# A change to a kernel

A Trainium2 kernel in raw Bass. Each change is traced through the code before it is run; then its result is given, and at the end why.

## The inputs

From the reference program:

~~~python
D_MODEL = 1024
BATCH = 1
SEQ = 256
DEPTH = 1
RET_WIDTH = D_MODEL
RET_HEADS = 8
RET_HEAD_DIM = RET_WIDTH // RET_HEADS
RET_CHUNK = 128
ROPE_BASE = 10000.0
LRU_WIDTH = D_MODEL
LRU_BLOCKS = 8
LRU_BLOCK_DIM = LRU_WIDTH // LRU_BLOCKS
LRU_C = 8.0
CONV_WIDTH = 4
MIX_WIDTH = RET_WIDTH + LRU_WIDTH
IN_SPLITS = (RET_WIDTH, 2 * RET_WIDTH, 3 * RET_WIDTH, 4 * RET_WIDTH, 4 * RET_WIDTH + LRU_WIDTH)
IN_WIDTH = 4 * RET_WIDTH + 2 * LRU_WIDTH
NORM_EPS = 1e-6
D_MIX = D_MODEL
HEAD_DIM = 64
ATTN_WIDTH = D_MIX // 2
CONV_WIDTH_2 = D_MIX // 4
POOL_WIDTH = D_MIX - ATTN_WIDTH - CONV_WIDTH_2
N_ATTN_HEADS = ATTN_WIDTH // HEAD_DIM
POOL_WINDOWS = (2, 4, 8, 16)
N_POOL_GROUPS = len(POOL_WINDOWS)
POOL_GROUP = POOL_WIDTH // N_POOL_GROUPS
CONV_K = 3
MOBA_BLOCK = 256
MOBA_TOP_K = 3
NUM_BUCKETS = 32
MAX_DISTANCE = 1024
D_FF = ((8 * D_MODEL // 3 + 255) // 256) * 256
IN_COLS = 3 * ATTN_WIDTH + 3 * CONV_WIDTH_2 + POOL_WIDTH
DEEPNORM_ALPHA = (2.0 * DEPTH) ** 0.25
def setup_inputs(seed=0):
    out = dict(first_inputs(seed))
    for name, value in second_inputs(seed + 1).items():
        if name != "x":
            out[name + "_2"] = value
    for name, value in third_inputs(seed + 2).items():
        if name != "x":
            out[name + "_3"] = value
    return out
def setup_inputs(seed=0):
    import zlib
    import numpy as np
    out = dict(_drawn_inputs(seed))
    spreads = {}
    factors = {'conv_b': 3.721,
     'gate_a_b': 8.0,
     'gate_x_b': 8.0,
     'mem_norm_3': 8.0,
     'ffn1_norm_3': 5.315,
     'xattn_norm_3': 8.0,
     'ffn2_norm_3': 5.523,
     'rwkv_w1_3': 8.0,
     'rwkv_w2_3': 8.0,
     'rwkv_a0_3': 6.872,
     'rwkv_k_k_3': 8.0,
     'rwkv_k_a_3': 5.341,
     'rwkv_ln_w_3': 6.423,
     'rwkv_ln_b_3': 8.0,
     'gmlp_v_norm_3': 33.467,
     'gmlp_b_s_3': 5.336}
    for name, (base, spread) in spreads.items():
        noise = np.random.default_rng([zlib.crc32(name.encode()), seed]).standard_normal(out[name].shape)
        drawn = base * np.exp(spread * noise) if base else spread * noise
        out[name] = __import__('jax').numpy.asarray(drawn.astype(out[name].dtype))
    for name, factor in factors.items():
        out[name] = (out[name] * factor).astype(out[name].dtype)
    return out
~~~

## The kernel

This version passes the check below. Parts that the changes do not touch are left out, as marked.

~~~python
import math
from contextlib import ExitStack
import numpy as np
import concourse.bass as bass
from concourse import mybir
F32 = mybir.dt.float32
ALU = mybir.AluOpType
ACT = mybir.ActivationFunctionType
AX = mybir.AxisListType
P = 128
T = 256
C = 1024
KB = C // P
# ... lines 14 to 16 left out
FF = 2816
FFI = FF // 256
# ... lines 19 to 30 left out
    unit, bank, out = 0, 0, {}
    for name, np_, nd in stages:
        out[name] = (unit, bank)
        unit, bank = unit + np_ + nd, bank + np_
# ... lines 35 to 131 left out
        self.S = Sems(nc, ctx)
# ... lines 133 to 139 left out
        self.rstd = sb("rstd", [P, 512])
# ... lines 141 to 145 left out
        self.big = sb("work", [P, NWORK + 1, KB, T])
        self.work = [self.big[:, i] for i in range(NWORK)]
        self.sq = self.big[:, NWORK]
        self.small = sb("small", [P, 256])
        self.xg = self.work[6]
# ... lines 151 to 157 left out
        self.ps = ctx.enter_context(nc.psum_tensor("ps", [P, 8, 512], F32))
    def p(self, name, j=0, n=1):
        return self.par[:, PCOL[name] + j:PCOL[name] + j + n]
    def c(self, name):
        a, b = CCOL[name]
        return self.con[:, a:b]
# ... lines 164 to 223 left out
def norm_units(c, pe, name, k):
    n0, q0 = PLAN[name]
    if name == "l0_ffn1":
        pe.wait_ge(c.S["fast_read"], FAST_G["mem_v"] + 3)
# ... lines 228 to 230 left out
    pe.wait_ge(c.S["xn_ready"], 8 * NK[k] + 8)
def d_unit(c, pe, n, x2, first, last, j=None, before={}):
    c.wait_loaded(pe, n, j)
    w = c.ring[:, n % UNITS, :].rearrange("p (k n) -> p k n", k=2)
    for m in range(KB):
        if m in before:
            before[m]()
        for k in range(2):
            mm = c.nc.tensor.matmul(c.ps[:, 4 + m // 2, (m % 2) * T:(m % 2) * T + T],
                                    w[:, k, m * P:m * P + P], x2(k),
                                    start=first and k == 0 and m % 2 == 0, stop=last and k == 1,
                                    skip_group_check=True)
        if last and m in (1, 3, 5):
# ... lines 244 to 258 left out
def rms_scalar(c, act, k, r):
    for b in range(4):
        act.wait_ge(c.S["h_ready"], 4 * r + b + 1)
# ... lines 262 to 264 left out
def squares(c, k, b, src):
    c.nc.scalar.activation(c.sq[:, 2 * b:2 * b + 2, :], src[:, 2 * b:2 * b + 2, :], ACT.Square)\
        .then_inc(c.S["sq_ready"], 1)
def gains(c, k, b):
    for m in (2 * b, 2 * b + 1):
        c.nc.scalar.activation(c.xg[:, m, :], c.h[:, m, :], ACT.Copy, scale=c.p(*NORM_GAIN[NORMS[k]](m)))\
            .then_inc(c.S["xg_ready"], 1)
def rms_root(c, act, k):
    act.wait_ge(c.S["mean_sq_ready"], k + 1)
    c.nc.scalar.activation(c.std[:, 0:T], c.ps[:, 4, 0:T], ACT.Sqrt, bias=c.eps[:, 0:1])\
        .then_inc(c.S["std_ready"], 1)
def lone_root(c, act, k):
    act.wait_ge(c.S["mean_sq_ready"], k + 1)
    c.nc.scalar.activation(c.small[:, 232:234], c.ps[:, 4, 0:2], ACT.Sqrt, bias=c.eps[:, 0:1])\
        .then_inc(c.S["std_ready"], 1)
def lone_recip(c, dve, k):
    dve.wait_ge(c.S["std_ready"], k + 1)
    c.nc.vector.reciprocal(c.small[:, 234:236], c.small[:, 232:234]).then_inc(c.S["rstd_ready"], 1)
    dve.wait_ge(c.S["rstd_spread"], 1 if NORMS[k] == "l0_mix" else 2)
    return c.ps[:, 4, T:2 * T]
def lone_tensor(c, pe, k):
    mm = c.nc.tensor.matmul
    for b in range(KB):
        pe.wait_ge(c.S["sq_ready"], 4 * k + b // 2 + 1)
        for n in range(2):
            ins = mm(c.ps[:, 4, n:n + 1], c.sq[:, b, n * P:n * P + P], c.c("mean_c")[:, 0:1],
                     start=b == 0 and n == 0, stop=b == KB - 1, skip_group_check=True)
    ins.then_inc(c.S["mean_sq_ready"], 1)
    pe.wait_ge(c.S["rstd_ready"], k + 1)
    for n in range(2):
# ... lines 295 to 311 stand in the diff
        return
    dve.wait_ge(c.S["sq_ready"], 4 * k + b + 1)
    if b > 1:
        dve.wait_ge(c.S["sq_added"], folded(k) - folds(k) + b - 1)
    c.nc.vector.tensor_tensor(c.sq[:, 0:2, :], c.sq[:, 0:2, :], c.sq[:, 2 * b:2 * b + 2, :], ALU.add)\
        .then_inc(c.S["sq_added"], 1)
def gain_blocks(c, b, gain, src):
    for m in (2 * b, 2 * b + 1):
        c.nc.vector.tensor_scalar(c.xg[:, m, :], src[:, m, :], c.p(*gain(m)), None, ALU.mult)\
            .then_inc(c.S["xg_ready"], 1)
def rms_recip(c, dve, k):
    dve.wait_ge(c.S["std_ready"], k + 1)
    c.nc.vector.reciprocal(c.rstd[:, 0:T], c.std[:, 0:T]).then_inc(c.S["rstd_ready"], 1)
    dve.wait_ge(c.S["rstd_ready"], k + 1)
def rms_vector(c, dve, name, out):
    rms_recip(c, dve, NK[name])
    dve.wait_ge(c.S["xg_ready"], 8 * GAINED.index(name) + 8)
    for b in range(KB):
        c.nc.vector.tensor_tensor(out[:, b, :], c.xg[:, b, :], c.rstd[:, 0:T], ALU.mult)\
            .then_inc(c.S["xn_ready"], 1)
def rms_vector_gain(c, dve, k, gain, out, src):
    rms_recip(c, dve, k)
    for b in range(KB):
        c.nc.vector.scalar_tensor_tensor(out=out[:, b, :], in0=src[:, b, :], scalar=c.p(*gain(b)),
                                         in1=c.rstd[:, 0:T], op0=ALU.mult, op1=ALU.mult)\
            .then_inc(c.S["xn_ready"], 1)
def rescaled(c, dve, name, u, out):
    n0, q0 = PLAN[name]
    c.wait_done(dve, n0 + u)
    rstd = c.rstd[:, 0:T].rearrange("p (a t) -> p a t", a=1).to_broadcast([P, 2, T])
    c.read(c.nc.vector.tensor_tensor(out, c.bank(q0 + u).rearrange("p (m t) -> p m t", m=2), rstd, ALU.mult),
           q0 + u)
def wait_bank(c, dve, name, n, b):
    if b < 3:
        dve.wait_ge(c.S["bank_complete"], 3 * DPROJ.index(name) + b + 1)
    else:
        c.wait_done(dve, n)
AFTER = {"b1_out": "b1_out", "l0_ffn1": "l0_mix", "rw_out": "l0_x", "l0_xo": "l0_ffn2", "l0_ffn2": "l1_ffn1",
         "l1_ffn1": "l1_mix", "gm_out": "l1_x", "l1_xo": "l1_ffn2", "l1_ffn2": "final"}
def add_residual(c, dve, name, n, scale):
    r, k = RESID.index(name), NK[AFTER[name]]
    for b in range(4):
        wait_bank(c, dve, name, n, b)
        c.nc.vector.scalar_tensor_tensor(
            out=c.h[:, 2 * b:2 * b + 2, :], in0=c.ps[:, 4 + b, :].rearrange("p (m t) -> p m t", m=2),
            scalar=scale, in1=c.h[:, 2 * b:2 * b + 2, :], op0=ALU.mult, op1=ALU.add)\
            .then_inc(c.S["h_ready"], 1)
# ... lines 359 to 362 left out
FAST_ORDER = ["b1_fast", "mem_k", "b2_ffn", "mem_v", "l0_ffn1", "l0_x", "l0_ffn2", "l1_ffn1", "gm", "l1_x", "l1_ffn2"]
PREPS = 3
def fast_counts():
    unit_of, first_out, out = [], {}, 0
    first_unit_of = {}
    for name in FAST_ORDER:
# ... lines 369 to 372 left out
        elif name == "b2_ffn":
            start, units, outs = PLAN[name][0], 3 * FFI, 2 * FFI + 4
# ... lines 375 to 377 left out
            start, units, outs = PLAN[name + "q"][0] + 2, 6, 6
        else:
            start, units, outs = PLAN[name][0] + 2, 3 * FFI - 2, 2 * (FFI - 1) + 4
        first_unit_of[name], first_out[name] = len(unit_of), out
        unit_of += range(start, start + units)
# ... lines 383 to 388 stand in the diff
    return spread_count(2 * i + 2) - 16
def tiles(z):
    return 2 if z < FAST_Z["mem_k"] else PREPS
def early_tile(c, z):
    if z % 2:
        flat = c.work[4][:, :, :].rearrange("p a b -> p (a b)")[:, 0:1536]
# ... lines 395 to 409 left out
def prepare_weights(c, pool, name, part=slice(None)):
    S, v = c.S, c.nc.gpsimd
    i = FAST_ORDER.index(name)
    end = FAST_Z[FAST_ORDER[i + 1]] if i + 1 < len(FAST_ORDER) else len(FAST_UNIT)
    for z in range(FAST_Z[name], end)[part]:
# ... lines 415 to 425 left out
def fast_base(g):
    if g < FAST_G["mem_k"]:
        return 2 * (g % 2)
    if any(0 <= g - FAST_G[name] < 4 for name in ("mem_k", "mem_v")):
        return 2 - 2 * (g % 2)
    return 4 + 2 * (g % 2)
# ... lines 432 to 438 stand in the diff
    left = {"p1": lambda k: w[:, k, 0, 0, :], "p2": lambda k: w[:, k, 1, 0, :], "p4": lambda k: w[:, k, 1, 1, :],
            "p7": lambda k: w[:, k, 0, 1, :], "p5": lambda k: s[:, 0, k, :], "p6": lambda k: s[:, 1, k, :],
            "p3": lambda k: s[:, 2, k, :]}
    right = {"p1": lambda k: xs(k, 0, 0), "p2": lambda k: xs(k, 1, 0), "p3": lambda k: xs(k, 1, 1),
             "p5": lambda k: ts(k, 0), "p7": lambda k: ts(k, 1), "p6": lambda k: ts(k, 2), "p4": lambda k: ts(k, 3)}
    for b, group in enumerate((("p1", "p2", "p6", "p3"), ("p5", "p7", "p4"))):
        if b and between:
            between()
        for i, p in enumerate(group):
            if p == "p6" and before_t:
                before_t()
            for j, k in enumerate(pairs):
# ... lines 451 to 459 stand in the diff
def ffn_view(c, i):
    return (c.work[i // 4][:, 2 * (i % 4):2 * (i % 4) + 2, :].rearrange("p j t -> p (j t)"),
            c.work[3 + i // 4][:, 2 * (i % 4):2 * (i % 4) + 2, :].rearrange("p j t -> p (j t)"))
def fast_tensor(c, pe, name, f):
    S = c.S
# ... lines 465 to 468 left out
    x, xt = (c.h, c.work[6]) if name == "b2_ffn" else (c.xn, c.work[7])
    xt = xt[:, :, :].rearrange("p a b -> p (a b)").rearrange("p (s k t) -> p s k t", s=4, k=4)
    g = FAST_G[name]
    def free(g):
        if g >= 2:
            pe.wait_ge(S["fast_read"], g - 1)
    for u in range(plain, 2 * FFI):
# ... lines 476 to 483 left out
    hid = [ffn_view(c, i) for i in range(FFI)]
    def h_x(k, j, t):
        return hid[k % FFI][0][:, j * T + t * P:j * T + t * P + P]
    def h_t(k, m):
        return hid[k % FFI][1][:, m * P:m * P + P]
    for u in range(FFI):
        n, z = n0 + 2 * FFI + u, FAST_Z[name] + 2 * FFI - plain + u
        pe.wait_ge(S["fw_ready"], 4 * z + 4)
        at = 4 * u
        while at < 4 * u + 4:
            np_ = at // FFI
            pairs = range(at, min(4 * u + 4, FFI * np_ + FFI))
            if at % FFI == 0:
                free(g)
# ... lines 498 to 504 stand in the diff
            at = pairs[-1] + 1
        ins.then_inc(S[f"unit_done{n % UNITS}"], 1)
def copy_first(c, act, g):
    act.wait_ge(c.S["fast_bank0"], g + 1)
    c.nc.scalar.activation(first_product(c, g), fast_bank(c, g, 0)[:, 0:P], ACT.Copy).then_inc(c.S["fast_p1"], 1)
def fast_scalar(c, act, name, f):
    S, nc = c.S, c.nc
    _, q0 = PLAN[name]
    g = FAST_G[name]
    def first(g):
        copy_first(c, act, g)
    for i in range(FFI):
        if i == 0:
            c.wait_read(act, q0)
        else:
            first(g)
            act.wait_ge(S["fast_read"], g + 1)
        if i >= 2:
            act.wait_ge(S["spread"], spread_count(f, i - 2) + 1)
        nc.scalar.activation(c.th[:, i % 2, :], c.t1[:, i % 2, :], ACT.Tanh, scale=0.5)\
            .then_inc(S["tanh_ready"], 1)
        if i:
            first(g + 1)
            g += 2
    r = RESID.index(name)
    if AFTER[name] in ("l0_mix", "final"):
        try_root(c, act, 2 if AFTER[name] == "l0_mix" else 4)
    for b in range(4):
# ... lines 533 to 539 stand in the diff
    v, S = c.nc.vector, c.S
    two = c.ps[:, fast_base(g):fast_base(g) + 2, :].rearrange("p b n -> p (b n)")
    dve.wait_ge(S["fast_p1"], g + 1)
# ... lines 543 to 554 stand in the diff
    v = c.nc.vector
    x = x[:, :, :].rearrange("p (k j) (h t) -> p k j h t", j=2, h=2)
    xt = xt[:, :, :].rearrange("p a b -> p (a b)").rearrange("p (s k t) -> p s k t", s=4, k=4)
    b = [[x[:, :, j, h, :] for h in range(2)] for j in range(2)]
# ... lines 559 to 564 left out
def fast_vector(c, dve, name, f, ch):
    S, v = c.S, c.nc.vector
    n0, q0 = PLAN[name]
    g = FAST_G[name]
    dve.wait_ge(S["xn_ready"], 8 * NK[name] + 8)
    spread_input(c, dve, c.xn, c.work[7], S["spread"], spread_count(f))
    for i in range(FFI):
# ... lines 572 to 576 left out
        else:
            fast_sum(c, dve, g, gate, lambda: c.wait_done(dve, n0 + 2 * i), ch)
            fast_sum(c, dve, g + 1, up, lambda: c.wait_done(dve, n0 + 2 * i + 1), ch)
            dve.wait_ge(S["fast_read"], g + 2)
            g += 2
        dve.wait_ge(S["tanh_ready"], FFI * f + i + 1)
# ... lines 583 to 595 left out
def fast_residual(c, dve, name, f, scale, ch):
    S, r = c.S, RESID.index(name)
    if name == "gm_out":
        g = FAST_G["gm"] + 14
    elif f is None:
        g = FAST_G[name[:-1]] + 2
    else:
        g = FAST_G[name] + 2 * (FFI - 1)
    def complete(b):
        if f is None and name != "gm_out":
            c.wait_done(dve, PLAN[name][0] + b)
        elif f is None:
            c.wait_done(dve, PLAN[name][0] + 2 * b + 1)
        elif b < 3:
# ... lines 610 to 626 stand in the diff
GAINED = [n for n in NORMS if n != "mem"]
def gain_of(name, layer=0):
    return lambda b: (name, 8 * layer + b)
NORM_GAIN = {"b1_out": gain_of("norm_out_g"), "final": gain_of("final_norm_3")}
for _i in range(2):
    for _name, _gain in (("ffn1", "ffn1_norm_3"), ("mix", "mix_norm_3"), ("x", "xattn_norm_3"), ("ffn2", "ffn2_norm_3")):
        NORM_GAIN[f"l{_i}_{_name}"] = gain_of(_gain, _i)
RESID = ["b1_out", "l0_ffn1", "rw_out", "l0_xo", "l0_ffn2",
         "l1_ffn1", "gm_out", "l1_xo", "l1_ffn2"]
HR = {name: 4 * i + 4 for i, name in enumerate(RESID)}
DPROJ = ["b1_out", "b2_out", "b2_ffn"] + [n for n in RESID[1:] if n not in ("gm_out", "l0_xo", "l1_xo")]
def b1_scalar(c, act):
    S, nc, W = c.S, c.nc, c.work
    rms_root(c, act, NK["b1_in"])
    act.wait_ge(S["b1_pad"], 2)
    nc.scalar.activation(c.small[:, 8:16], c.small[:, 0:8], ACT.Exp, scale=-1.0).then_inc(S["b1_lru_act"], 1)
# ... lines 643 to 647 left out
    def lru_gates(n):
# ... lines 649 to 652 left out
        bank = c.ps[:, 6 + n % 2, :]
        nc.scalar.activation(tmp[:, 0, :], bank[:, 0:T], ACT.Tanh, scale=0.5,
                             bias=c.small[:, 64 + n:65 + n]).then_inc(S["b1_gate_r"], 1)
        nc.scalar.activation(tmp[:, 1, :], bank[:, T:2 * T], ACT.Tanh, scale=0.5,
                             bias=c.small[:, 72 + n:73 + n]).then_inc(S["b1_gate_i"], 1)
        act.wait_ge(S["b1_gate_r"], n + 1)
        for s, (col, f) in enumerate(((80, ACT.Exp), (88, ACT.Tanh), (80, ACT.Tanh), (96, ACT.Exp))):
            nc.scalar.activation(tmp[:, 2 + s, :], tmp[:, 0, :], f, scale=c.small[:, col + n:col + n + 1],
                                 bias=c.small[:, col + n:col + n + 1]).then_inc(S["b1_gate_ready"], 1)
    n0, q0 = PLAN["b1_q"]
    for u in range(8):
# ... lines 664 to 666 left out
        else:
            copy_first(c, act, u - 2)
            act.wait_ge(S["fast_read"], u - 2 + 1)
# ... lines 670 to 679 left out
    for u in range(4):
        copy_first(c, act, 6 + u)
        act.wait_ge(S["fast_read"], 6 + u + 1)
# ... lines 683 to 699 left out
    for p in range(5):
# ... lines 701 to 708 left out
        if p < 4:
            act.wait_ge(S["b1_o"], p + 1)
            nc.scalar.activation(c.t1[:, 0, :], c.ps[:, 6, :], ACT.Copy).then_inc(S["b1_o_read"], 1)
# ... lines 712 to 715 left out
def b1_tensor(c, pe):
    S, nc, W = c.S, c.nc, c.work
# ... lines 718 to 740 left out
    for u in range(2, 12):
# ... lines 742 to 746 left out
        else:
            pe.wait_ge(S["fast_read"], z - 1)
# ... lines 749 to 792 left out
    def gate_unit(u, between=None):
        p_unit(c, pe, ng + u, qg + u, c.xn, between=between)
    scores(0)
    pe.wait_ge(S["fast_read"], 9)
    gate_unit(0)
    gate_unit(1)
    pe.wait_ge(S["fast_read"], 10)
# ... lines 800 to 816 left out
def b1_vector(c, dve, ch):
    S, nc, W = c.S, c.nc, c.work
# ... lines 819 to 832 left out
    dve.wait_ge(S["xn_ready"], 8)
# ... lines 834 to 879 left out
    def turned(u):
        head = W[u // 4][:, 2 * (u % 4):2 * (u % 4) + 2, :].rearrange("p a b -> p (a b)")
        dve.wait_ge(S["fast_read"], u - 2 + 1)
        dve.wait_ge(S["b1_half_turn"], 2 * u + 2)
        turn = v.tensor_tensor(c.t1[:, u % 2, :], c.hid[:, u % 2, :], c.c("sin"), ALU.mult)
# ... lines 885 to 982 left out
def at(v, step, j):
    return v if j is None else j * step + v
def ln_tensor(c, pe, k):
    S, mm = c.S, c.nc.tensor.matmul
# ... lines 987 to 1007 left out
def ln_scalar(c, act, k):
    S = c.S
# ... lines 1010 to 1017 left out
    def kept(u):
        if k == 0:
            return
        act.wait_ge(S["fast_read"], g + u + 1)
        A(token_view(c.work[9])[:, :, u * 256:u * 256 + 256].rearrange("p t (i n) -> p i t n", i=2),
          c.hid[:, u % 2, :].rearrange("p (i t n) -> p i t n", i=2, t=2), ACT.Copy).then_inc(S["mem_v_kept"], 1)
# ... lines 1024 to 1041 left out
def ln_vector(c, dve, k, n, gain, ch):
    S, v = c.S, c.nc.vector
    for b in range(4):
# ... lines 1045 to 1047 left out
        else:
            g, new = FAST_G["b2_ffn"] + 2 * FFI + b, c.t1[:, b % 2, :]
            fast_sum(c, dve, g, new, lambda: wait_bank(c, dve, "b2_ffn", n, b), ch)
            dve.wait_ge(S["fast_read"], g + 1)
# ... lines 1052 to 1065 left out
    for b in range(1, 4):
# ... lines 1067 to 1069 left out
        v.tensor_tensor(c.sq[:, 0:2, :], c.sq[:, 0:2, :], ln_square(c, b), ALU.add).then_inc(S["ln_sum"], 1)
# ... lines 1071 to 1101 left out
def b2_views(c):
    W = c.work
    class V:
# ... lines 1105 to 1111 left out
        sums = [W[5][:, 2 * i:2 * i + 2, :] for i in range(4)]
# ... lines 1113 to 1117 left out
def b2_tensor(c, pe):
    S, nc, V, mm = c.S, c.nc, b2_views(c), c.nc.tensor.matmul
    norm_units(c, pe, "b2_q", "b1_out")
    pe.wait_ge(S["rstd_ready"], NK["b1_out"] + 1)
# ... lines 1122 to 1142 left out
    def unit(name, between=None):
        n0, q0 = PLAN[name]
        p_unit(c, pe, n0, q0, c.h, between=between)
    def turn(hd):
        pe.wait_ge(S["b2_prob"], hd + 1)
        if hd >= 1:
            pe.wait_ge(S["b2_pt"], hd)
        for k in range(3):
            ins = nc.tensor.transpose(c.ps[:, 6, k * P:k * P + P], V.logit[hd % 4][:, k * P:k * P + P], c.c("ident"))
        ins.then_inc(S["b2_turned"], 1)
    def outputs(p):
# ... lines 1154 to 1164 left out
        for e in range(2):
            hd = 64 * (2 * p + e)
            mm(c.ps[64 * e:64 * e + 64, 7, col + P:col + T], V.v[:, 1, hd:hd + 64], V.pt[e][:, T:T + P],
               start=False, stop=True, skip_group_check=True).then_inc(S["b2_o"], 1)
# ... lines 1169 to 1189 left out
        ins = mm(c.ps[:, 5, b * T:b * T + T], c.wpool[:, b, :], V.pooled[:, b, :], start=True, stop=True)
# ... lines 1191 to 1204 left out
def mem_unit(c, pe, u, before_t=None, between=None):
    name, S = "mem_k" if u < 4 else "mem_v", c.S
# ... lines 1207 to 1215 left out
    elif u % 4 > 1:
        pe.wait_ge(S["fast_read"], g - 1)
# ... lines 1218 to 1220 left out
def b2_scalar(c, act):
    S, nc, V = c.S, c.nc, b2_views(c)
# ... lines 1223 to 1237 left out
    for s in range(11):
        if s < 8:
            act.wait_ge(S["b2_max"], s + 1)
            lg = V.logit[s % 4]
            nc.scalar.activation(lg[:, 0:P], lg[:, 0:P], ACT.Exp, bias=c.small[:, 2 * s:2 * s + 1],
                                 accum_out=c.small[:, 32 + 2 * s:33 + 2 * s]).then_inc(S["b2_exp"], 1)
            nc.scalar.activation(lg[:, P:384], lg[:, P:384], ACT.Exp, bias=c.small[:, 2 * s + 1:2 * s + 2],
                                 accum_out=c.small[:, 33 + 2 * s:34 + 2 * s]).then_inc(S["b2_exp"], 1)
# ... lines 1246 to 1250 left out
        if 2 <= s < 10:
# ... lines 1252 to 1255 left out
            nc.scalar.activation(V.pt[hd % 2], c.ps[:, 6, 0:384], ACT.Copy).then_inc(S["b2_pt"], 1)
# ... lines 1257 to 1264 left out
def b2_vector(c, dve, ch):
    S, nc, V = c.S, c.nc, b2_views(c)
# ... lines 1267 to 1273 left out
    dve.wait_ge(S["xn_ready"], 8 * NK["mem"] + 8)
# ... lines 1275 to 1323 left out
            v.tensor_reduce(m[:, 64:65], lg[:, 0:P], AX.X, ALU.max).then_inc(S["vector_step"], 1)
# ... lines 1325 to 1339 left out
        ins = v.tensor_scalar(V.mix[:, 6 + b, :], c.ps[:, 5, b * T:b * T + T], c.p("pool_scale_2", b), None,
                              ALU.mult)
# ... lines 1342 to 1355 left out
def conv_scalar(c, act, V):
    S, nc = c.S, c.nc
    n0, q0 = PLAN["b2_ffn"]
    def tap0(i, g):
        src = (c.t1, c.hid)[g][:, i % 2, :]
        act.wait_ge(S["fast_read"], FAST_G["b2_ffn"] + 2 * i + 1 + g)
        nc.scalar.activation(conv_bank(c, g), src, ACT.Copy).then_inc(S["b2_tap0"], 1)
        for m in range(2):
            nc.scalar.activation(V.cv[2 * g + i % 2][:, m, :], src[:, m * T:m * T + T], ACT.Identity,
                                 scale=conv_column(c, "ffn_conv_w_2", 2, i, g, m),
                                 bias=conv_column(c, "ffn_conv_b_2", 0, i, g, m)).then_inc(S["b2_tap0"], 1)
    def keep(i):
        act.wait_ge(S["spread"], spread_count(0, i) + 1)
        nc.scalar.activation(conv_bank(c, 3), ffn_view(c, i)[0], ACT.Copy).then_inc(S["b2_kept"], 1)
# ... lines 1370 to 1382 left out
def conv_vector(c, dve, V, ch):
    S, v = c.S, c.nc.vector
# ... lines 1385 to 1412 left out
    for i in range(FFI):
        fast_sum(c, dve, FAST_G["b2_ffn"] + 2 * i, c.t1[:, i % 2, :], lambda: c.wait_done(dve, n0 + 2 * i), ch)
# ... lines 1415 to 1418 left out
        fast_sum(c, dve, FAST_G["b2_ffn"] + 2 * i + 1, c.hid[:, i % 2, :], lambda: c.wait_done(dve, n0 + 2 * i + 1), ch)
# ... lines 1420 to 1427 left out
def token_view(w):
    return w[:, :, :].rearrange("p a b -> p (a b)").rearrange("p (m n) -> p m n", m=2)
# ... lines 1430 to 1446 left out
def xattn_tensor(c, pe, i):
    S, nc, W, mm = c.S, c.nc, c.work, c.nc.tensor.matmul
# ... lines 1449 to 1452 left out
    def fast_unit(u):
        pe.wait_ge(S["fw_ready"], 4 * (z0 + u - 2) + 4)
        pe.wait_ge(S["fast_read"], g0 + u - 3)
# ... lines 1456 to 1505 left out
    for u in range(4):
# ... lines 1507 to 1509 left out
        fast_products(c, pe, n0 + u, z, range(4),
# ... lines 1511 to 1513 left out
                      before_last=(lambda: pe.wait_ge(S["x_o_read"], 4 * i + 4)) if u == 0 else None)\
            .then_inc(S[f"unit_done{(n0 + u) % UNITS}"], 1)
def xattn_scalar(c, act, i, r):
    S, nc, W = c.S, c.nc, c.work
# ... lines 1518 to 1531 left out
    for s in range(7):
        if s == 3:
            probabilities_kept(1)
        if s < 4:
            act.wait_ge(S["x_max"], 4 * i + s + 1)
            for n in range(2):
                nc.scalar.activation(W[2][:, 2 * s + n, :], c.bank(q0 + s)[:, n * T:n * T + T], ACT.Exp,
                                     scale=1.0 / 16, bias=c.small[:, 4 * s + n:4 * s + n + 1],
# ... lines 1540 to 1558 left out
    S, W, v, m = c.S, c.work, c.nc.vector, c.small
# ... lines 1560 to 1610 left out
def gmlp_tensor(c, pe):
    S, W, mm = c.S, c.work, c.nc.tensor.matmul
# ... lines 1613 to 1615 left out
    def fast_unit(u, token_major=False):
        pe.wait_ge(S["fw_ready"], 4 * (z0 + u) + 4)
        pe.wait_ge(S["fast_read"], g0 + u - 1)
        fast_products(c, pe, n0 + u, z0 + u, range(4),
                      lambda k, j, t: c.xn[:, 2 * k + j, t * P:t * P + P], lambda k, m: xt[:, m, k, :],
                      g0 + u, True, True, (lambda: pe.wait_ge(S["gm_spread"], 4)) if u == 0 else None, token_major)\
# ... lines 1622 to 1651 left out
    for u in range(8):
        n, z = n0 + 14 + u, z0 + 14 + u
        pe.wait_ge(S["fw_ready"], 4 * z + 4)
        if u % 2 == 0:
            pe.wait_ge(S["fast_read"], g - 1)
# ... lines 1657 to 1664 left out
def gmlp_scalar(c, act):
    S, nc, W = c.S, c.nc, c.work
# ... lines 1667 to 1669 left out
    act.dma_start(W[3][:, :, :].rearrange("p a b -> p (a b)"),
                  c.spatial_b.rearrange("(a n) -> a n", a=1).to_broadcast([P, 2048])).then_inc(S["gm_loaded"], 16)
# ... lines 1672 to 1676 left out
    for u in range(8):
        copy_first(c, act, g0 + u)
        act.wait_ge(S["fast_read"], g0 + u + 1)
# ... lines 1680 to 1685 left out
        for n in range(2):
            nc.scalar.activation((c.sq, W[6])[n][:, u, :], dst[n], ACT.Square,
                                 accum_out=c.small[:, 16 + 8 * n + u:17 + 8 * n + u]).then_inc(S["gm_sq"], 1)
    act.wait_ge(S["gm_prepared"], 2)
    nc.scalar.activation(c.small[:, 4:6], c.small[:, 2:4], ACT.Sqrt).then_inc(S["gm_std"], 1)
    def gelu(u):
        copy_first(c, act, g0 + 8 + u)
        act.wait_ge(S["fast_read"], g0 + 8 + u + 1)
        nc.scalar.activation(gm_pair(c, u + 2), c.t1[:, u % 2, :], ACT.Gelu_apprx_tanh).then_inc(S["gm_w"], 1)
    def keep(p):
        act.wait_ge(S["gm_y"], p + 1)
        nc.scalar.activation(c.ps[:, p % 4, :], gm_pair(c, p), ACT.Copy).then_inc(S["gm_kept"], 1)
# ... lines 1698 to 1711 left out
    for b in range(4):
        copy_first(c, act, g0 + 14 + b)
        act.wait_ge(S["h_ready"], 4 * r + b + 1)
        squares(c, NK["l1_x"], b, c.h)
        gains(c, NK["l1_x"], b)
def gmlp_vector(c, dve, ch):
    S, W, v, m = c.S, c.work, c.nc.vector, c.small
    g0, n0 = FAST_G["gm"], PLAN["gm_v"][0]
    rms_vector(c, dve, "l1_mix", c.xn)
    dve.wait_ge(S["xn_ready"], 8 * NK["l1_mix"] + 8)
# ... lines 1722 to 1796 left out
def rw_views(c):
# ... lines 1798 to 1801 left out
    class V:
# ... lines 1803 to 1809 left out
        vt, kt, bt, at = blocks(tab[:, 1024:3072]), c.xn, W[3], c.sq
# ... lines 1811 to 1864 left out
def rw_tensor(c, pe):
    S, nc, W, V, mm = c.S, c.nc, c.work, rw_views(c), c.nc.tensor.matmul
    tr = nc.tensor.transpose
    ident = c.c("ident")
    pe.wait_ge(S["h_ready"], HR["l0_ffn1"] - 1)
    lone_tensor(c, pe, NK["l0_mix"])
# ... lines 1871 to 1883 left out
        ins = mm(c.ps[:, 5, 0:T], V.lora1[:, k, 128:256], W[6][:, k, :], start=k == 0, stop=k == KB - 1)
    ins.then_inc(S["rw_lora_mm"], 1)
    def gate_tail():
        pe.wait_ge(S["rw_lora_g"], 1)
        mm(c.ps[:, 7, 0:T], c.c("sum_4"), c.sq[:, 4, :], start=True, stop=True).then_inc(S["rw_lora_mm"], 1)
    def low_rank(p):
# ... lines 1890 to 1900 left out
        for i, (b0, o) in enumerate(blocks):
            rows = slice(32 * i, 32 * i + 32)
            mm(c.ps[:, b0, T:2 * T], V.lora_gt[rows, o], c.sq[rows, 2, :], start=False, stop=True,
               skip_group_check=True).then_inc(S["rw_z_mm"], 1)
# ... lines 1905 to 1944 left out
    for p in range(4):
        two = (2 * p, 2 * p + 1)
# ... lines 1947 to 2004 left out
    for l in range(1, 6):
        turned, z_base = solve_banks(l)
# ... lines 2007 to 2050 left out
    def y_products(j, left, right, first=False):
        for b in range(4 * j, 4 * j + 4):
            for n in range(2):
                for e in range(2):
                    for cc in range(2):
                        at = 128 * (b % 4) + 64 * n
# ... lines 2057 to 2060 left out
    def s_products(ch, left, right, first=False):
# ... lines 2062 to 2079 left out
    def y_state(ch, j):
        n, cc = ch // 2, ch % 2
        for b in range(4 * j, 4 * j + 4):
            for e in range(2):
                at = 128 * (b % 4) + 64 * n
# ... lines 2085 to 2109 left out
    for i, (first, n) in enumerate(HEAD_ROOTS):
        pe.wait_ge(S["rw_y_sq"], 3 + first // 4)
# ... lines 2112 to 2123 left out
def rw_scalar(c, act):
    S, nc, W, V = c.S, c.nc, c.work, rw_views(c)
# ... lines 2126 to 2142 left out
    def low_rank(b):
# ... lines 2144 to 2147 left out
        A(W[5][:, b, :], c.ps[:, b0, T:2 * T], ACT.Copy).then_inc(S["rw_z_read"], 1)
# ... lines 2149 to 2152 left out
    A(c.sq[:, 4, :], c.ps[:, 6, 0:T], ACT.Copy).then_inc(S["rw_lora_g"], 1)
    A(c.sq[0:64, 0, :], c.ps[0:64, 4, 0:T], ACT.Tanh).then_inc(S["rw_lora_act"], 1)
    A(c.sq[64:128, 0, :], c.ps[64:128, 4, 0:T], ACT.Copy).then_inc(S["rw_lora_act"], 1)
    A(c.sq[:, 3, :], c.ps[:, 5, 0:T], ACT.Tanh, scale=0.5).then_inc(S["rw_lora_g"], 1)
    act.wait_ge(S["rw_lora_mm"], 2)
    A(c.sq[:, 5, :], c.ps[:, 7, 0:T], ACT.Tanh, scale=0.5).then_inc(S["rw_lora_g"], 1)
# ... lines 2159 to 2177 left out
    def exps(p):
# ... lines 2179 to 2182 left out
        A(V.grow[p % 2], c.xn[:, pair, :], ACT.Exp, scale=DECAY_SCALE).then_inc(S["rw_exp"], 1)
        A(c.xn[:, pair, :], c.xn[:, pair, :], ACT.Exp, scale=-DECAY_SCALE).then_inc(S["rw_exp"], 1)
    def evict(p):
# ... lines 2186 to 2188 left out
        A(rw_split(V.low[:, pair, :]), two_banks(c, 1, 1, 0, 64), ACT.Copy).then_inc(S["rw_copied"], 1)
        for dst, bank, v in ((V.bt, 5, 3), (V.at, 0, 4), (V.kt, 5, 6)):
# ... lines 2191 to 2217 left out
    for g in range(4):
        act.wait_ge(S["rw_post_mm"], 4 + g + 1)
        A(both_solved(c, 2 * g), solved_bank(c, post_bank(g)), ACT.Copy, scale=-1.0).then_inc(S["rw_copied"], 1)
# ... lines 2221 to 2233 left out
    for i, (first, n) in enumerate(HEAD_ROOTS):
        head_root(i, first, n)
def rw_vector(c, dve, ch):
    S, W, V, v = c.S, c.work, rw_views(c), c.nc.vector
# ... lines 2238 to 2242 left out
    rstd = lone_recip(c, dve, NK["l0_mix"])
    dve.wait_ge(S["xg_ready"], 8 * GAINED.index("l0_mix") + 8)
    for b in range(KB):
        v.tensor_tensor(c.pad[:, b, 1:T + 1], c.xg[:, b, :], rstd, ALU.mult).then_inc(S["xn_ready"], 1)
        dve.wait_ge(S["xn_ready"], 8 * NK["l0_mix"] + b + 1)
# ... lines 2248 to 2254 left out
    v.tensor_scalar(c.sq[:, 1, :], c.sq[:, 3, :], 1.0, 0.5, ALU.add, ALU.mult).then_inc(S["rw_lora_act"], 1)
    dve.wait_ge(S["rw_lora_g"], 3)
    v.tensor_scalar(c.sq[:, 2, :], c.sq[:, 5, :], 1.0, 0.5, ALU.add, ALU.mult).then_inc(S["rw_lora_act"], 1)
# ... lines 2258 to 2321 left out
        v.tensor_tensor(rw_split(V.gk[sl]), two_banks(c, 6, 1, 0, 128), masked("before"), ALU.mult)\
# ... lines 2323 to 2350 left out
    for l in range(1, 6):
        turned, z_base = solve_banks(l)
# ... lines 2353 to 2358 left out
        for j in range(2):
            dve.wait_ge(S["rw_solve_mm"], solve_step("q", l, j))
            for g in (2 * j, 2 * j + 1):
                x = rw_split(V.inv[:, 2 * g:2 * g + 2, :])
                v.tensor_tensor(x, x, two_blocks(turned, g), ALU.subtract).then_inc(S["rw_inv"], 1)
# ... lines 2364 to 2377 left out
    for i in range(3):
        end = V.pend[:, :, i:i + 1].to_broadcast([P, 8, 64])
        q = c.ps[:, i, :].rearrange("p (b i) -> p b i", b=8)
        dve.wait_ge(S["rw_q"], i + 1)
        if i == 0:
            v.tensor_tensor(V.state[0], q, end, ALU.mult).then_inc(S["rw_state"], 1)
        else:
            ch.step(v.tensor_tensor(V.state[i], V.state[i - 1], q, ALU.add))
            v.tensor_tensor(V.state[i], V.state[i], end, ALU.mult).then_inc(S["rw_state"], 1)
# ... lines 2387 to 2404 left out
def b3_scalar(c, act):
    rms_root(c, act, NK["l0_ffn1"])
    fast_scalar(c, act, "l0_ffn1", 1)
    rw_scalar(c, act)
    xattn_scalar(c, act, 0, RESID.index("rw_out"))
    ffn3(c, "l0_ffn2", 2)[0](act)
    ffn3(c, "l1_ffn1", 3)[0](act)
    gmlp_scalar(c, act)
# ... lines 2413 to 2418 stand in the diff
    rw_tensor(c, pe)
    xattn_tensor(c, pe, 0)
    ffn3(c, "l0_ffn2", 2)[1](pe)
    ffn3(c, "l1_ffn1", 3)[1](pe)
    gmlp_tensor(c, pe)
# ... lines 2424 to 2430 stand in the diff
    xattn_vector(c, dve, 0, ch)
    ffn3(c, "l0_ffn2", 2)[2](dve, ch)
    ffn3(c, "l1_ffn1", 3)[2](dve, ch)
# ... lines 2434 to 2445 stand in the diff
def build(nc, x, params, consts, late_consts, stream, decay, gates, rel_bias, w_pool, bias_rows, mem, lora1,
          lora_wa, lora_g, spatial, spatial_b, out):
    with ExitStack() as ctx:
        c = Ctx(nc, ctx, None)
        S = c.S
# ... lines 2451 to 2453 left out
        def _(sp):
            sp.dma_start(c.par[:, 0:8], params[:, 0:8]).then_inc(S["x_loaded0"], 16)
            for i in range(2):
                sp.dma_start(c.h[:, 4 * i:4 * i + 4, :], x[:, 4 * i:4 * i + 4, :]).then_inc(S[f"x_loaded{i}"], 16)
                sp.dma_start(c.ring[:, 0, 1024 * i:1024 * i + 1024], stream[0, :, 1024 * i:1024 * i + 1024])\
                    .then_inc(S["unit_loaded0" if i else "first_half"], 16)
            sp.dma_start(c.par[:, 8:N_PARAMS], params[:, 8:N_PARAMS]).then_inc(S["par_loaded"], 16)
            for s in range(1, UNITS):
                sp.dma_start(c.ring[:, s, :], stream[s]).then_inc(S[f"unit_loaded{s}"], 16)
            with sp.Fori(1, N_UNITS // UNITS) as r:
                for s in range(UNITS):
                    unit = sp.snap(r * UNITS + s)
# ... lines 2466 to 2474 stand in the diff
            act.dma_start(c.con[:, 0:N_COMMON], consts[:, 0:N_COMMON]).then_inc(S["common_loaded"], 16)
            act.wait_ge(S["b1_pad"], 1)
            nc.scalar.activation(c.std[:, 0:1], c.eps[:, 0:1], ACT.Sqrt).then_inc(S["std_tried"], 1)
            for b in range(4):
                act.wait_ge(S[f"x_loaded{b // 2}"], 16 if b > 1 else 32)
                squares(c, NK["b1_in"], b, c.h)
            act.dma_start(c.con[:, N_COMMON:consts.shape[1]], consts[:, N_COMMON:]).then_inc(S["con_loaded"], 16)
            act.dma_start(c.gates[:, :, :, :], gates).then_inc(S["decay_loaded"], 16)
            act.dma_start(c.table[:, 0:4, :], decay[:, 0:4, :]).then_inc(S["decay_loaded"], 16)
            act.wait_ge(S["std_tried"], 1)
# ... lines 2485 to 2490 stand in the diff
            b2_tensor(c, pe)
            b3_tensor(c, pe)
        @block.vector
        def _(dve):
            ch = Chain(dve, S["vector_step"])
# ... lines 2496 to 2499 left out
        def _(pool):
# ... lines 2501 to 2505 left out
            pool.dma_start(bias_rows.rearrange("h p y -> h p y"),
                           c.relg[0:8, :].rearrange("h (a y) -> h a y", a=1).to_broadcast([8, P, 384]))\
# ... lines 2508 to 2513 left out
            pool.wait_ge(S["h_ready"], HR["b1_out"])
            pool.dma_start(c.work[7][:, :, :], mem).then_inc(S["late_loaded"], 16)
# ... lines 2516 to 2525 left out
            pool.wait_ge(S["h_ready"], HR["l0_ffn1"])
# ... lines 2527 to 2551 left out
def fast_d_units(w):
    pairs = w.shape[0] // 256
# ... lines 2554 to 2558 left out
def kernel(**inputs):
# ... lines 2560 to 2594 left out
    arrays["decay"] = DECAY.reshape(P, 8, 384)
    arrays["x"] = np.ascontiguousarray(a["x"][0].T.reshape(KB, P, T).transpose(1, 0, 2))
    arrays["gates"] = np.ascontiguousarray(
        np.stack([a["gate_a_w"], a["gate_x_w"]]).transpose(2, 0, 1, 3))
    arrays["rel_bias"] = np.ascontiguousarray(a["rel_bias_2"].T)
# ... lines 2600 to 2604 left out
    arrays["mem"] = np.ascontiguousarray(a["mem_3"][0].T.reshape(KB, P, T).transpose(1, 0, 2))
    lora = np.concatenate([a["rwkv_w1_3"][0], a["rwkv_a1_3"][0], a["rwkv_g1_3"][0]], 1)
    arrays["lora1"] = np.ascontiguousarray(lora.reshape(KB, P, -1).transpose(1, 0, 2))
    arrays["lora_wa"] = np.concatenate([a["rwkv_w2_3"][0], a["rwkv_a2_3"][0]], 0)
    arrays["lora_g"] = np.ascontiguousarray(a["rwkv_g2_3"][0])
    arrays["spatial"] = np.ascontiguousarray(a["gmlp_w_s_3"][0].transpose(2, 0, 1)).reshape(P, KB, T)
    arrays["spatial_b"] = a["gmlp_b_s_3"].reshape(-1)
# ... lines 2612 to 2619 stand in the diff
~~~

## The check

Each version is built for the chip and then run in the instruction-level simulator with its race detector on. The run must end, and the outputs must be finite and agree with the reference within bounds. A version can fail by a data race, a semaphore race, a deadlock, NaN or inf, wrong values, a read of memory that it has not written, or a refusal by the build. The simulator fills memory that was never written with NaN and refuses most reads of bytes that still belong to an earlier tile.

## Change 1, to the kernel above

~~~diff
--- before.py
+++ after.py
@@ -295,17 +295,42 @@
         ins = mm(c.ps[:, 4, T + n * P:T + n * P + P], c.small[:, 234 + n:235 + n].to_broadcast([P, P]), c.c("ident"),
                  start=True, stop=True)
     ins.then_inc(c.S["rstd_spread"], 1)
+def final_bank(c, n):
+    return c.ps[:, 2 * n:2 * n + 2, :].rearrange("p b f -> p (b f)")
+def final_tensor(c, pe):
+    S, k, mm = c.S, NK["final"], c.nc.tensor.matmul
+    def sums(b, first=False, last=False):
+        for n in range(2):
+            ins = mm(c.ps[:, 4, n:n + 1], c.sq[:, b, n * P:n * P + P], c.c("mean_c")[:, 0:1],
+                     start=first and n == 0, stop=last, skip_group_check=True)
+        return ins
+    def turn(m):
+        for n in range(2):
+            ins = c.nc.tensor.transpose(final_bank(c, n)[:, m * P:m * P + P], c.xg[:, m, n * P:n * P + P], c.c("ident"))
+        return ins
+    pe.wait_ge(S["xg_ready"], 8 * GAINED.index("final") + 6)
+    for m in range(6):
+        turn(m)
+    pe.wait_ge(S["sq_added"], folded(k))
+    sums(0, first=True)
+    sums(1)
+    pe.wait_ge(S["sq_ready"], 4 * k + 4)
+    sums(6)
+    sums(7, last=True).then_inc(S["mean_sq_ready"], 1)
+    pe.wait_ge(S["xg_ready"], 8 * GAINED.index("final") + 8)
+    turn(6)
+    turn(7).then_inc(S["rstd_spread"], 1)
 def rms_tensor(c, pe, k):
     pe.wait_ge(c.S["sq_added"], folded(k))
     for b in range(2):
         mm = c.nc.tensor.matmul(c.ps[:, 4, 0:T], c.c("mean_c"), c.sq[:, b, :], start=b == 0, stop=b == 1)
     mm.then_inc(c.S["mean_sq_ready"], 1)
 def folds(k):
-    return 0 if NORMS[k] in ("l0_mix", "final") else 3
+    return {"l0_mix": 0, "final": 2}.get(NORMS[k], 3)
 def folded(k):
     return sum(folds(i) for i in range(k + 1))
 def add_squares(c, dve, k, b):
-    if folds(k) == 0:
+    if b > folds(k) or folds(k) == 0:
         return
     if b == 0:
         dve.wait_ge(c.S["sq_ready"], 4 * k + 1)
@@ -383,6 +408,7 @@
         out += outs
     return unit_of, first_unit_of, first_out
 FAST_UNIT, FAST_Z, FAST_G = fast_counts()
+LAST_G = FAST_G["l1_ffn2"] + 2 * (FFI - 1) + 3
 def spread_count(f, i=-1):
     return 4 * ((FFI + 1) * f + i + 1) + 16 * (f // 2)
 def x_count(i):
@@ -432,7 +458,7 @@
 def fast_bank(c, g, b):
     return c.ps[:, fast_base(g) + b, :]
 def fast_products(c, pe, n, z, pairs, xs, ts, g, first, last, before_t=None, token_major=False,
-                  before_last=None, between=None):
+                  before_last=None, between=None, turned=False):
     mm = c.nc.tensor.matmul
     w = c.ring[:, n % UNITS, :].rearrange("p (k j i n) -> p k j i n", k=4, j=2, i=2)
     s = prep_tile(c, z)
@@ -451,9 +477,15 @@
                 if p == "p1" and before_last and j == len(pairs) - 1:
                     before_last()
                 sides = (left[p](k % 4), right[p](k))
-                ins = mm(fast_bank(c, g, b)[:, i * P:i * P + P], *(sides[::-1] if token_major else sides),
-                         start=first and i == 0 and j == 0, stop=last and j == len(pairs) - 1,
+                apart = p == "p4" and g == LAST_G
+                if apart and first and j == 0:
+                    pe.wait_ge(c.S["fast_read"], g)
+                ins = mm(c.ps[:, 5, 0:P] if apart else fast_bank(c, g, b)[:, i * P:i * P + P],
+                         *(sides[::-1] if token_major else sides),
+                         start=first and (i == 0 or apart) and j == 0, stop=last and j == len(pairs) - 1,
                          skip_group_check=True)
+            if p == "p7" and turned:
+                ins.then_inc(c.S["fast_bank0"], 1)
         if last and b == 0:
             ins.then_inc(c.S["fast_bank0"], 1)
     return ins
@@ -498,7 +530,8 @@
             if np_ == 0:
                 pe.wait_ge(S["spread"], spread_count(f, pairs[-1]) + 4)
             end = pairs[-1] % FFI == FFI - 1
-            ins = fast_products(c, pe, n, z, pairs, h_x, h_t, g, at % FFI == 0, end)
+            ins = fast_products(c, pe, n, z, pairs, h_x, h_t, g, at % FFI == 0, end,
+                                turned=end and g == LAST_G)
             if end and np_ < 3:
                 ins.then_inc(S["bank_complete"], 1)
             g += end
@@ -533,7 +566,8 @@
         first(g + b)
         act.wait_ge(S["h_ready"], 4 * r + b + 1)
         squares(c, NK[AFTER[name]], b, c.h)
-        gains(c, NK[AFTER[name]], b)
+        if g + b != LAST_G:
+            gains(c, NK[AFTER[name]], b)
 def first_product(c, g):
     return (c.std, c.rstd)[g % 2][:, T:T + P]
 def fast_sum(c, dve, g, out, complete, ch):
@@ -543,12 +577,21 @@
     p1 = first_product(c, g).rearrange("p (a t) -> p a t", a=1).to_broadcast([P, 2, P])
     ch.step(v.tensor_tensor(out.rearrange("p (a t) -> p a t", a=4)[:, 0:4:3, :],
                             two[:, P:3 * P].rearrange("p (a t) -> p a t", a=2), p1, ALU.add))
-    complete()
+    if g == LAST_G:
+        dve.wait_ge(S["fast_bank0"], g + 2)
+    else:
+        complete()
     u2 = out[:, 3 * P:4 * P].rearrange("p (a t) -> p a t", a=1).to_broadcast([P, 2, P])
     ch.step(v.tensor_tensor(out[:, P:3 * P].rearrange("p (a t) -> p a t", a=2),
                             two[:, 4 * P:6 * P].rearrange("p (a t) -> p a t", a=2), u2, ALU.add))
     ch.step(v.tensor_tensor(out[:, 3 * P:4 * P], two[:, 4 * P:5 * P], out[:, 2 * P:3 * P], ALU.add))
     mid = out[:, P:3 * P].rearrange("p (a t) -> p a t", a=2)
+    if g == LAST_G:
+        v.tensor_tensor(out[:, P:2 * P], two[:, 3 * P:4 * P], out[:, P:2 * P], ALU.add)
+        complete()
+        v.tensor_tensor(out[:, 2 * P:3 * P], c.ps[:, 5, 0:P], out[:, 2 * P:3 * P], ALU.add)\
+            .then_inc(S["fast_read"], 1)
+        return
     v.tensor_tensor(mid, two.rearrange("p (a t) -> p a t", a=8)[:, 3:7:3, :], mid, ALU.add)\
         .then_inc(S["fast_read"], 1)
 def spread_input(c, dve, x, xt, sem, count):
@@ -610,17 +653,24 @@
             dve.wait_ge(S["bank_complete"], 3 * DPROJ.index(name) + b + 1)
         else:
             c.wait_done(dve, PLAN[name][0] + 3 * FFI - 1)
+    end = AFTER[name] == "final"
     for b in range(4):
         out = c.t1[:, b % 2, :]
+        if b and end:
+            add_squares(c, dve, NK["final"], b - 1)
         fast_sum(c, dve, g + b, out, lambda: complete(b), ch)
         dve.wait_ge(S["fast_read"], g + b + 1)
         c.nc.vector.scalar_tensor_tensor(
             out=c.h[:, 2 * b:2 * b + 2, :], in0=out.rearrange("p (m t) -> p m t", m=2),
             scalar=scale, in1=c.h[:, 2 * b:2 * b + 2, :], op0=ALU.mult, op1=ALU.add)\
             .then_inc(S["h_ready"], 1)
-        if b:
+        if b and not end:
             add_squares(c, dve, NK[AFTER[name]], b - 1)
-    add_squares(c, dve, NK[AFTER[name]], 3)
+    if end:
+        dve.wait_ge(S["h_ready"], 4 * r + 4)
+        gain_blocks(c, 3, NORM_GAIN["final"], c.h)
+    else:
+        add_squares(c, dve, NK[AFTER[name]], 3)
 NORMS = ["b1_in", "b1_out", "mem", "l0_ffn1", "l0_mix", "l0_x", "l0_ffn2",
          "l1_ffn1", "l1_mix", "l1_x", "l1_ffn2", "final"]
 NK = {name: i for i, name in enumerate(NORMS)}
@@ -2413,6 +2463,11 @@
     xattn_scalar(c, act, 1, None)
     ffn3(c, "l1_ffn2", 4)[0](act)
     lone_root(c, act, NK["final"])
+    act.wait_ge(c.S["rstd_ready"], NK["final"] + 1)
+    act.wait_ge(c.S["rstd_spread"], 2)
+    for i in range(2):
+        c.nc.scalar.activation(token_view(c.work[8])[:, 1, 512 * i:512 * i + 512], c.ps[:, 2 + i, :], ACT.Copy,
+                               scale=c.small[:, 235:236]).then_inc(c.S["out_scaled"], 1)
 def b3_tensor(c, pe):
     ffn3(c, "l0_ffn1", 1)[1](pe)
     pe.wait_ge(c.S["late_loaded"], 32)
@@ -2424,7 +2479,7 @@
     xattn_tensor(c, pe, 1)
     ffn3(c, "l1_ffn2", 4)[1](pe)
     pe.wait_ge(c.S["h_ready"], HR["l1_ffn2"] - 1)
-    lone_tensor(c, pe, NK["final"])
+    final_tensor(c, pe)
 def b3_vector(c, dve, ch):
     ffn3(c, "l0_ffn1", 1)[2](dve, ch)
     rw_vector(c, dve, ch)
@@ -2434,12 +2489,11 @@
     gmlp_vector(c, dve, ch)
     xattn_vector(c, dve, 1, ch)
     ffn3(c, "l1_ffn2", 4)[2](dve, ch)
-    rstd = lone_recip(c, dve, NK["final"])
-    dve.wait_ge(c.S["xg_ready"], 8 * GAINED.index("final") + 8)
-    rstd = rstd.rearrange("p (a t) -> p a t", a=1).to_broadcast([P, 2, T])
-    for b in range(4):
-        c.nc.vector.tensor_tensor(c.h[:, 2 * b:2 * b + 2, :], c.xg[:, 2 * b:2 * b + 2, :], rstd, ALU.mult)\
-            .then_inc(c.S["xn_ready"], 1)
+    lone_recip(c, dve, NK["final"])
+    dve.wait_ge(c.S["rstd_ready"], NK["final"] + 1)
+    for i in range(2):
+        c.nc.vector.tensor_scalar(token_view(c.work[8])[:, 0, 512 * i:512 * i + 512], c.ps[:, i, :],
+                                  c.small[:, 234:235], None, ALU.mult).then_inc(c.S["xn_ready"], 1)
 def skewed(flat, offset, n):
     return bass.AP(tensor=flat.tensor, offset=flat.offset + offset,
                    ap=[[383, P], [P * 384, 8], [1, n]])
@@ -2466,9 +2520,8 @@
                     sp.wait_ge(S[f"unit_done{s}"], r)
                     sp.dma_start(c.ring[:, s, :], stream[bass.ds(unit, 1)].rearrange("a p n -> (a p) n"))\
                         .then_inc(S[f"unit_loaded{s}"], 16)
-            for i in range(2):
-                sp.wait_ge(S["xn_ready"], 8 * NK["final"] + 2 * i + 2)
-                sp.dma_start(out[:, 4 * i:4 * i + 4, :], c.h[:, 4 * i:4 * i + 4, :]).then_inc(S["out_stored"], 16)
+            sp.wait_ge(S["xn_ready"], 8 * NK["final"] + 2)
+            sp.dma_start(out[:, 0, :], token_view(c.work[8])[:, 0, :]).then_inc(S["out_stored"], 16)
             sp.wait_ge(S["out_stored"], 32)
         @block.scalar
         def _(act):
@@ -2485,6 +2538,8 @@
             b1_scalar(c, act)
             b2_scalar(c, act)
             b3_scalar(c, act)
+            act.wait_ge(S["out_scaled"], 2)
+            act.dma_start(out[:, 1, :], token_view(c.work[8])[:, 1, :]).then_inc(S["out_stored"], 16)
         @block.tensor
         def _(pe):
             b1_tensor(c, pe)
@@ -2612,8 +2667,8 @@
     nc = bacc.Bacc("TRN2", target_bir_lowering=False, num_devices=1)
     args = {n: nc.dram_tensor(n, v.shape, F32, kind="ExternalInput").ap() for n, v in arrays.items()}
     args["bias_rows"] = nc.dram_tensor("bias_rows", (8, P, 384), F32, kind="Internal").ap()
-    args["out"] = nc.dram_tensor("out", (P, KB, T), F32, kind="ExternalOutput").ap()
+    args["out"] = nc.dram_tensor("out", (P, 2, C), F32, kind="ExternalOutput").ap()
     build(nc, **args)
     r = run(nc, [arrays], core_ids=[0])
     o = np.asarray(r.results[0]["out"])
-    return np.ascontiguousarray(o.transpose(1, 0, 2).reshape(C, T).T)[None]
+    return np.ascontiguousarray(o.transpose(1, 0, 2).reshape(T, C))[None]
~~~

### Trace

1. The diff, hunk by hunk.
 - `final_bank`/`final_tensor`: PE transposes `xg` into banks 0-3, token sums go to `ps[:,4,0:2]`.
 - `folds`: final changes from 0 to 2, and `add_squares` gains a guard.
 - `LAST_G`: `FAST_G["l1_ffn2"]+23`.
 - `fast_products`: p4 of `LAST_G` moves to bank 5 columns 0:128, with a `fast_read` wait; `turned` adds one `fast_bank0` increment after p7.
 - `fast_tensor`: passes `turned`.
 - `fast_scalar`: skips the last `gains`.
 - `fast_sum`: waits on `fast_bank0` and splits the last addition.
 - `fast_residual`: for final, adds squares earlier and makes gain block 3 on DVE.
 - `b3_scalar`/`b3_vector`: scale banks 2,3 and 0,1 into `work[8]`, semaphore `out_scaled`.
 - SP and ACT each store half of `out`; the host reshape changes.

2. Banks of the last product group. `fast_base` gives `4 + 2 * (g % 2)`. The printed sizes are even (24, 26, 6). The sizes of `b1_fast` and `gm` are in left-out lines, but b1 runs g = 0 to 9, and gm reaches offset 14 plus 4 outputs, so both appear even. `LAST_G` is then odd: banks 6 and 7, with `LAST_G-1` in 4 and 5. Could p4 in bank 5 overwrite products of `LAST_G-1`? PE does `pe.wait_ge(c.S["fast_read"], g)`, and sum g-1 raises `fast_read` to exactly g with its last PSUM read. Closed.

3. Can that PE wait deadlock? The 44 pairs come in units of 4; np_=3 begins at pair 33, in unit 8 (pairs 32..35). Sum `LAST_G-1` needs `fast_bank0` >= g, `fast_p1` and `bank_complete` for b=2. All PE increments behind these come at pair 32, before the wait. It does not need the unit's `unit_done`. ACT's `first(g+2)` waits for h_ready of b=1, which DVE has given. No cycle.

4. Accumulation bits. p5 is i==0 and starts bank 7; p7 follows without start. p4 at pair 33 has `first and (i == 0 or apart) and j == 0`, true once, and clears bank 5 only. Pairs 34 and 35, and the later calls with `first` False, accumulate. Nothing else writes bank 5 in between. The Trainium skill's PSUM page says a start clears the whole bank in the written quadrants; bank 5 holds no live group by step 2.

5. `fast_bank0`. Before `LAST_G` it is g; the last p3 makes g+1, and the last p7 of the call with `turned` makes g+2. ACT waits for g+1, DVE for g+2. Both increments are PE's, in order, and no later group follows. When DVE reads bank 7 (p5, p7), PE writes bank 5: different banks, so no collision.

6. Arithmetic of the split. Before: `two` blocks 3 (p3) and 6 (p4) were added to out blocks 1 and 2. Now block 3 goes to `out[:, P:2P]`, then after `complete()` bank 5 goes to `out[:, 2P:3P]`. The same sum. `complete` for b=3 waits for the last unit, after p4. Out block 3 was computed earlier by a `ch.step` from block 2 before p4, as before. Each operation has one PSUM tensor operand.

7. The addition to `out[:, P:2P]` has no increment. Is it visible to the residual operation? The residual waits `fast_read >= g+b+1`, raised by the following DVE instruction. The PSUM page states VectorE's queue is strict FIFO, so the later operation's completion follows the earlier one's. The Trainium skill warns only of a read with no semaphore between; here one is awaited. The pair itself touches disjoint blocks. This remains a small doubt about the race detector.

8. Squares, k=11. DVE before sum b=1: `add_squares(0)`, wanting sq_ready 45; ACT gives that after h_ready of b=0. Before b=2: wants 46, adds blocks 2:4. Before b=3: wants 47 and `sq_added` of the first addition, adds 4:6. Every ACT square depends only on a sum already issued and on `first`, which PE feeds without these folds. b=3 is never folded. `folded(11)` is the prefix plus 2; no earlier prefix changes, and l0_mix still returns.

9. Gain counters. ACT gives 6 `xg_ready` increments, b=0..2; `g + b` equals `LAST_G` only at b=3 of l1_ffn2. Could DVE's two increments arrive before ACT's, meeting the `+6` wait falsely? DVE's gains follow sum `LAST_G`, which needs `fast_p1` from `first(g+3)`, behind ACT's gains of b=2 on the FIFO. So 6 is ACT's alone, 8 is all. `gain_blocks` waits for h_ready 4r+4 before reading `h[:,6:8]`, and uses columns 6 and 7 of the final gain. ACT squares read the same `h`: reads only.

10. `final_tensor`. Transposes m=0..5 land at columns m*128 of banks 0,1 (n=0) and 2,3 (n=1). Each is 128 columns, inside one bank. The products of l1_ffn2 live in 4..7, and the plain-unit reads on DVE precede `h_ready` HR-1, which PE has awaited. Sums: `sums(0)` n=0 starts bank 4, n=1 overwrites its cleared column; blocks 1, 6, 7 add. Content is (0+2+4)+(1+3+5)+6+7, all eight. Bank 4's previous products were read with fast sum b=2, before the same `h_ready`. DVE may still read bank 5, another bank.

11. Root and scaling. ACT reads bank 4 after `mean_sq_ready`, while PE writes turn(6), turn(7) in banks 1 and 3. `rstd_spread` reaches 1 at l0_mix and 2 at turn(7). DVE then reads 0,1 and ACT 2,3: disjoint. Each has awaited `rstd_ready` k+1 for `small[:,234]` or `[:,235]`. Column 234+n is the reciprocal of the root of token n*128+p, matching the transposed partition. ACT Copy with a pointer scale is the form `gains` already has.

12. `work[8]`: `token_view` gives [P,2,1024]. Its earlier owner stands in left-out lines; mem_v is kept in `work[9]`. Any PE reader is earlier on PE than turn(7), which both writers await. `xg` is `work[6]`, FFN views are 0..5, `xt` is 7: no overlap. DVE and ACT write halves 0 and 1.

13. Stores. SP waits for xn_ready 88+2 and DVE gives exactly two increments, so no wait is short. ACT waits for `out_scaled` 2. Each store adds 16 to `out_stored` and SP waits for 32, the full total. `Sems(nc, ctx)` receives no list of names; its body is left out. Host: [P,2,C] to (n,p,c) to [256,1024], right without the old transpose.

14. Weighing: no certain fault. The riskiest new access is p4 in bank 5 beside DVE's reads, closed by `pe.wait_ge(c.S["fast_read"], g)` before and `complete()` after. Next is the unincremented addition of step 7, closed by FIFO completion. The forecast is that the version passes.

Verdict before the run: it passes the check (chance of passing: 85 in 100).

### Result

The version passed the check. It also gave the right result on a Trainium2 chip.

## Why change 1 passed

A near version failed with a data race:

~~~text
PsumBankConflict: PSUM bank conflict (core 0): DVE READ(ps) and the earlier PE WRITE(ps) both use PSUM bank 7, partitions 0-31, and nothing orders them: the earlier instruction is PE instruction #8758 and engine DVE is only synchronized with PE instructions through #8754.
Prior Instruction I-11325 :  PE Matmult out=[dt.float32@ps_set+3840:[[4096, 128], [1, 128]]] in=[dt.float32@sb_work_set+11648:[[22528, 128], [1, 128]], dt.float32@sb_ring_set+10112:[[12288, 128], [1, 128]]] start_tensor_calc=False stop_tensor_calc=True tile_size=(128, 128) tile_position=(0, 0)  update:S[unit_done4]++1
[cut]
~~~

From that version to this one:

~~~diff
--- before.py
+++ after.py
@@ -478,6 +478,10 @@
                     before_last()
                 sides = (left[p](k % 4), right[p](k))
-                ins = mm(fast_bank(c, g, b)[:, i * P:i * P + P], *(sides[::-1] if token_major else sides),
-                         start=first and i == 0 and j == 0, stop=last and j == len(pairs) - 1,
+                apart = p == "p4" and g == LAST_G
+                if apart and first and j == 0:
+                    pe.wait_ge(c.S["fast_read"], g)
+                ins = mm(c.ps[:, 5, 0:P] if apart else fast_bank(c, g, b)[:, i * P:i * P + P],
+                         *(sides[::-1] if token_major else sides),
+                         start=first and (i == 0 or apart) and j == 0, stop=last and j == len(pairs) - 1,
                          skip_group_check=True)
             if p == "p7" and turned:
@@ -584,5 +588,9 @@
     mid = out[:, P:3 * P].rearrange("p (a t) -> p a t", a=2)
     if g == LAST_G:
+        v.tensor_tensor(out[:, P:2 * P], two[:, 3 * P:4 * P], out[:, P:2 * P], ALU.add)
         complete()
+        v.tensor_tensor(out[:, 2 * P:3 * P], c.ps[:, 5, 0:P], out[:, 2 * P:3 * P], ALU.add)\
+            .then_inc(S["fast_read"], 1)
+        return
     v.tensor_tensor(mid, two.rearrange("p (a t) -> p a t", a=8)[:, 3:7:3, :], mid, ALU.add)\
         .then_inc(S["fast_read"], 1)
~~~

The easiest place to break is the last product group. `fast_sum` for `LAST_G` no longer waits for the whole group: `dve.wait_ge(S["fast_bank0"], g + 2)` releases DVE after the last p7, so it reads p5 and p7 in bank 7 while PE still issues p4.

In the near version p4 went to `fast_bank(c, g, b)[:, i * P:i * P + P]` with i = 2. The message prints `ps_set+3840`, and 7 * 512 + 256 = 3840, so it is p4 in bank 7. DVE was synchronized through #8754 and the write is #8758. The last call covers pairs 40 to 43, so four p4 matmuls follow p7, which fits exactly. The DVE instruction is not printed; likely it is an addition after the early wait that reads `two[:, 4 * P:6 * P]` or `two[:, 4 * P:5 * P]`.

The message supplies the deciding rule, and the PSUM page agrees: two engines on one bank and quadrant need an order, whatever the columns.

Here p4 goes to `c.ps[:, 5, 0:P]`. `pe.wait_ge(c.S["fast_read"], g)` ensures that bank 5's previous group has been read, `(i == 0 or apart)` starts p4's own accumulation, and `complete()` holds DVE's bank 5 read until the last unit is done.

The trace in hindsight. Steps 2 to 5 decided it: the old readers of bank 5 are awaited, the start flag is set once, and DVE's early reads touch bank 7 while PE writes bank 5.

Step 2 inferred the parity of `LAST_G` partly from left-out sizes, and it did not list those of `mem_k` and `mem_v` among them. The near version's offset 3840 confirms bank 7 and so an odd `LAST_G`.

The doubt in step 7 about the addition without an increment is settled for the simulator, whose race detector accepted it, and the chip run gave the right result. Step 12 rested on left-out lines for the earlier use of `work[8]`, and step 13 for the body of `Sems`; the run found no fault in either.

To carry over. When a change lets DVE start on part of a PSUM group before PE has finished it, check that the products still to be written lie in another bank than those being read. For the bank they move to, check the wait on its old readers, the start flag and the wait before the new read.
